# A change to a kernel

A Trainium2 kernel in raw Bass. Each change is traced through the code before it is run; then its result is given, and at the end why.

## The inputs

From the reference program:

~~~python
D_MODEL = 1024
BATCH = 1
SEQ = 2048
DEPTH = 2
HEAD_DIM = 64
BLK = 128
ROPE_THETA = 500000.0
ROT_DIM = HEAD_DIM // 4
EPS = 1e-6
SGU_GROUPS = 8
SGU_WIDTH = SGU_GROUPS * HEAD_DIM
SGU_CHUNK = 128
DIL_GROUPS = ((128, 1), (512, 4), (2048, 16))
DIL_HPG = 4
DIL_HEADS = DIL_HPG * len(DIL_GROUPS)
DIL_WIDTH = DIL_HEADS * HEAD_DIM
SWA_Q_HEADS = 16
SWA_KV_HEADS = 2
SWA_WINDOW = 128
N_GROUPS = 4
EXPERTS_PER_GROUP = 8
N_EXPERTS = N_GROUPS * EXPERTS_PER_GROUP
EXPERT_FF = 256
TOP_K = 2
MOE_BLOCK = 128
N_EVEN = (DEPTH + 1) // 2
N_ODD = DEPTH // 2
IN_EVEN = 2 * SGU_WIDTH + 3 * DIL_WIDTH
OUT_EVEN = SGU_WIDTH + DIL_HPG * HEAD_DIM
EVEN_SPLITS = (SGU_WIDTH, 2 * SGU_WIDTH, 2 * SGU_WIDTH + DIL_WIDTH, 2 * SGU_WIDTH + 2 * DIL_WIDTH)
IN_ODD = (SWA_Q_HEADS + 2 * SWA_KV_HEADS) * HEAD_DIM
OUT_ODD = SWA_Q_HEADS * HEAD_DIM
ODD_SPLITS = (SWA_Q_HEADS * HEAD_DIM, (SWA_Q_HEADS + SWA_KV_HEADS) * HEAD_DIM)
kernel_name = "hybrid_sgu_dilated_swa_sink_hmoe"
~~~

The reference program's inputs, by name, type and shape:

~~~text
x: float32 [1, 2048, 1024]
positions: int32 [1, 2048]
norm_mix: float32 [2, 1024]
norm_ffn: float32 [2, 1024]
w_in_even: float32 [1, 1024, 3328]
w_out_even: float32 [1, 768, 1024]
sgu_norm: float32 [1, 512]
sgu_w: float32 [1, 8, 128, 128]
sgu_b: float32 [1, 8, 128]
qn_dil: float32 [1, 64]
kn_dil: float32 [1, 64]
w_in_odd: float32 [1, 1024, 1280]
w_out_odd: float32 [1, 1024, 1024]
qn_swa: float32 [1, 64]
kn_swa: float32 [1, 64]
sinks: float32 [1, 16]
w_router_g: float32 [2, 1024, 4]
b_router_g: float32 [2, 4]
w_router_e: float32 [2, 4, 1024, 8]
b_router_e: float32 [2, 4, 8]
w_gate: float32 [2, 32, 1024, 256]
w_up: float32 [2, 32, 1024, 256]
w_down: float32 [2, 32, 256, 1024]
~~~

## The kernel

This version passes the check below. Parts that the changes do not touch are left out, as marked.

~~~python
import concourse.bass as bass
from concourse import mybir
from contextlib import ExitStack, contextmanager
import numpy as np
F32 = mybir.dt.float32
F32R = mybir.dt.float32r
BF16 = mybir.dt.bfloat16
I32 = mybir.dt.int32
ACT = mybir.ActivationFunctionType
ALU = mybir.AluOpType
AX = mybir.AxisListType.X
P = 128
T = 2048
D = 1024
DK = D // P
NT = T // P
HD = 64
ROT = HD // 4
# ... lines 19 to 27 left out
QUAD = 4 * HD
GROUPS, EPG = 4, 8
NE = GROUPS * EPG
FF = 256
NL = GROUPS + NE
NBMAX = 68
NEG = -1e30
BIG = 1e6
class Count:
    def __init__(self, sem, credit=0):
        self.sem, self.credit = sem, credit
class Step:
# ... lines 40 to 42 left out
    def within(self, total):
        return not isinstance(self.n, int) or self.n < total
# ... lines 45 to 51 left out
def until(eng, count, k):
    eng.wait_ge(count.sem, k + count.credit)
def alone(eng, count, k, tick):
    eng.wait_ge(count.sem, k + count.credit)
    eng.sem_inc(tick, 1)
class Chain:
    def __init__(self, eng, sem, tick=None):
        self.eng, self.sem, self.tick = eng, sem, tick
        self.base, self.n = 0, 0
    def link(self, ins):
        ins.then_inc(self.sem, 1)
        self.n += 1
        self.eng.wait_ge(self.sem, self.base + self.n)
        if self.tick is not None:
            self.eng.sem_inc(self.tick, 1)
# ... lines 67 to 69 left out
    def meet(self):
        self.eng.wait_ge(self.sem, self.base + self.n)
        if self.tick is not None:
            self.eng.sem_inc(self.tick, 1)
def looped(eng, total, u, tail, step, chain=None, per=0, head=0):
    rounds = (total - tail) // u
# ... lines 76 to 78 left out
    with eng.Fori(head, rounds) as i:
# ... lines 80 to 87 left out
    for n in range(rounds * u, total):
        step(Step(n // u, n % u, u))
def rows(ap, n):
    v = ap.rearrange("(n p) c -> n p c", p=P)
    if isinstance(n, int):
        return v[n]
    return v[bass.ds(n, 1)].rearrange("a p c -> (a p) c")
class Kernel:
# ... lines 96 to 101 left out
    def phase(self, name):
        sems = []
        with ExitStack() as s:
            def sb(n, shape, dt=F32):
                return s.enter_context(self.nc.sbuf_tensor(f"{name}_{n}", shape, dt))
            def sem(n):
                sems.append(self.nc.alloc_semaphore(name=f"{name}_{n}"))
                return sems[-1]
            yield sb, sem, s.enter_context(self.nc.Block())
        self.nc.clear_and_free_semaphores(sems)
        self.nc.all_engine_barrier()
    def build(self):
        nc = self.nc
        with self.ctx:
            keep = lambda n, shape, dt=F32: self.ctx.enter_context(nc.sbuf_tensor(n, shape, dt))
            self.ident = keep("ident", [P, P])
            self.identb = keep("identb", [P, P], BF16)
            self.masks = keep("masks", [P, 2, 3 * P], BF16)
            self.before = keep("before", [P, P], BF16)
            self.onesb = keep("onesb", [P, P], BF16)
            self.expert_w = keep("expert_w", [P, 2, DK * 2 * FF + 2 * D])
# ... lines 123 to 129 stand in the diff
            self.tick_sp = self.ctx.enter_context(nc.semaphore("tick_sp"))
            self.weights_in = [self.ctx.enter_context(nc.semaphore(f"weights_in{i}")) for i in range(8)]
            self.up_in, self.down_in = ([[self.ctx.enter_context(nc.semaphore(f"{n}{l}{i}")) for i in range(2)] for l in range(2)]
                                        for n in ("up_in", "down_in"))
            self.rope_d = self.dram("rope_d", [T, ROT])
            self.q_d = self.dram("q_d", [T, D])
            self.k_d = self.dram("k_d", [T, DW])
            self.v_d = self.dram("v_d", [T, DW])
            self.a_d = self.dram("a_d", [T, SGU])
            self.o_d = self.dram("o_d", [T, 3 * (QUAD + 8)])
            self.k1_d = self.dram("k1_d", [T, 4 * HD])
            self.v1_d = self.dram("v1_d", [T, 2 * HD])
            self.o1_d = self.dram("o1_d", [T, D])
            self.h_d = [self.dram("h_d", [T, D]), self.out]
            self.y_d = self.dram("y_d", [2 * T, D])
            self.hn_d = [self.dram(f"hn{i}_d", [T, D]) for i in range(2)]
            self.lg_d = [self.dram(f"lg{i}_d", [T, NL]) for i in range(2)]
# ... lines 147 to 151 left out
            self.pieces = {
                "gate": [(even[:, :, c:c + n], slots[:, i % 3, :, 0:n], at, n, self.weights_in[i])
                         for i, (c, at, n) in enumerate(((0, 0, 512), (512, 512, 512), (2560, 1024, 384), (2944, 1408, 384)))],
# ... lines 155 to 160 left out
            for layer in range(2):
                with nc.sbuf_tensor(f"out_w{layer}", [P, 8 * D], F32) as self.out_w:
                    NK = (6, DK)[layer]
                    self.w_out = self.out_w[:, 0:NK * D].rearrange("p (k n) -> p k n", k=NK)
# ... lines 165 to 170 left out
def setup(K):
    nc, ps = K.nc, K.ps
    with K.phase("s") as (sb, sem, block):
        pos_i = sb("pos_i", [P, NT], I32)
# ... lines 175 to 179 left out
        table = sb("table", [P, NT, ROT])
        quarter = sb("quarter", [P, 1])
        zeros = sb("zeros", [P, D])
# ... lines 183 to 186 left out
        def _(sp):
            with nc.allow_non_contiguous_dma("2048 positions, once"):
                sp.dma_start(pos_i[:, :], K.x["positions"].rearrange("a (n p) -> p (a n)", p=P)).then_inc(pos_in, 16)
            src, place, _, _, there = K.pieces["gate"][0]
            sp.dma_start(place, src).then_inc(there, 16)
            sp.wait_ge(made, 1)
            sp.dma_start(K.out[T:T + P, :], zeros[:, :]).then_inc(stored, 16)
            sp.wait_ge(sin_done, 2)
            sp.dma_start(K.rope_d.rearrange("(n p) c -> p n c", p=P), table[:, :, :]).then_inc(stored, 16)
            sp.wait_ge(stored, 32)
        @block.gpsimd
        def _(g):
# ... lines 199 to 204 left out
            for m, base in enumerate((0, -1)):
                for at, b, c, s in ((slice(0, 2 * P), base, -1, 1), (slice(0, 2 * P), P, 1, -1), (slice(2 * P, 3 * P), base, -1, 1)):
                    own_.link(g.affine_select(out=K.masks[:, m, at], in_=K.masks[:, m, at], compare_op=ALU.is_ge,
                                              fill=NEG, base=b, pattern=[[s, at.stop - at.start]], channel_multiplier=c))
# ... lines 209 to 212 left out
            g.sem_inc(made, 1)
        @block.vector
        def _(v):
# ... lines 216 to 225 left out
            own_.link(nc.vector.tensor_scalar(turns[:, :, :], ang[:, :, :], float(1 / (2 * np.pi)), magic, ALU.mult, ALU.add))
# ... lines 227 to 229 left out
            for bits in (7, 16, 25, 60):
                part = np.floor(left * 2.0 ** bits) / 2.0 ** bits if bits < 60 else left
                left -= part
                own_.link(nc.vector.scalar_tensor_tensor(rest[:, :, :], turns[:, :, :], -float(part), rest[:, :, :],
                                                         ALU.mult, ALU.add))
# ... lines 235 to 237 left out
        def _(a):
            a.wait_ge(tab, 1)
            nc.scalar.activation(table[:, :, 0:HALF], ang[:, :, :], ACT.Sin, scale=-1.0, bias=quarter[:, 0:1]).then_inc(sin_done, 1)
            nc.scalar.activation(table[:, :, HALF:ROT], rest[:, :, :], ACT.Sin).then_inc(sin_done, 1)
def project_in(K, part):
# ... lines 243 to 254 left out
    with K.phase(f"in_{part}") as (sb, sem, block):
        w = sb("w", [P, 2, DK, sum(wd for _, wd in groups)], F32R)
        xt = sb("xt", [P, 2, D])
        hnT = sb("hnT", [P, 2, 2, DK, P], F32R)
        gain = sb("gain", [P, D])
# ... lines 260 to 276 left out
        if not even:
            terms = K.out_w[:, 0:6 * D].rearrange("p (j r c) -> p j r c", j=2, r=3)
            xn = K.out_w[:, 6 * D:8 * D].rearrange("p (j c) -> p j c", j=2)
# ... lines 280 to 282 left out
        summed = Count(sem("summed"))
# ... lines 284 to 286 left out
        xn_done, roped = Count(sem("xn_done"), 2), Count(sem("roped"))
        sum_x, rms_x = Count(sem("sum_x"), 1), Count(sem("rms_x"), 2)
        sum_q, rms_q = Count(sem("sum_q")), Count(sem("rms_q"))
        sum_v, rms_v = Count(sem("sum_v")), Count(sem("rms_v"))
        turned, x_high, x_low = Count(sem("turned"), 2), Count(sem("x_high")), Count(sem("x_low"), 1)
        grp, act_out = Count(sem("grp")), Count(sem("act_out"), G)
        stored = Count(sem("stored"), nb)
        vn_done, mixed, gated = Count(sem("vn_done")), Count(sem("mixed")), Count(sem("gated"), 1)
# ... lines 295 to 297 left out
        tp = ps[:, 0:D]
# ... lines 299 to 303 left out
        def _(sp):
            def load(s):
                j, n = s.slot(2), s.n
                if even:
                    alone(sp, turned, n - 1, K.tick_sp)
                    sp.dma_start(xt[:, j, :], rows(K.x["x"].rearrange("a t c -> (a t) c"), n)).then_inc(x_in[j], 16)
                    return
                if not isinstance(n, int) or n >= 2:
                    alone(sp, summed, n - 1, K.tick_sp)
                for r, src in enumerate((K.h_d[0], K.y_d[0:T], K.y_d[T:2 * T])):
                    sp.dma_start(terms[:, j, r, :], rows(src, n)).then_inc(x_in[j], 16)
            def store_sum(s):
                alone(sp, summed, s.n + 1, K.tick_sp)
# ... lines 317 to 319 left out
            def store(s):
                issue(s)
                sp.wait_ge(st, s.n * (16 * stores) + 16 * stores)
                sp.sem_inc(stored.sem, 1)
            def issue(s):
# ... lines 325 to 336 left out
                for dup in range(2):
                    sp.dma_start(rows(K.k1_d, n).rearrange("p (h d c) -> p h d c", h=2, d=2)[:, :, dup, :],
                                 qk_[:, b, D:D + 2 * HD].rearrange("p (h c) -> p h c", h=2)).then_inc(st, 16)
# ... lines 340 to 351 left out
            sp.sem_inc(stored.sem, stored.credit)
# ... lines 353 to 355 left out
            sp.dma_start(gain[:, :], K.x["norm_mix"][layer:layer + 1].broadcast_to([P, D])).then_inc(par_in, 16)
# ... lines 357 to 366 left out
            if gating:
                for n, (src, place, _, _, there) in enumerate(pieces[1:]):
                    if n == 2:
                        sp.wait_ge(w_low, 1)
                    sp.dma_start(place, src).then_inc(there, 16)
# ... lines 372 to 380 left out
        def _(a):
            def square(s):
# ... lines 383 to 388 left out
                for half in range(2):
                    until(a, sum_x, s.n * 2 + half)
                    nc.scalar.activation(junk, xt[:, j, 512 * half:512 * (half + 1)], ACT.Square,
                                         accum_out=ssx[:, j, half:half + 1]).then_inc(sum_x.sem, 1)
            def turn_out(s):
                until(a, turned, s.n + 1)
                nc.scalar.activation(hnT[:, s.slot(2), 0, :, :], tp.rearrange("p (k c) -> p k c", k=DK), ACT.Copy).then_inc(x_high.sem, 1)
            def group_out(s, gi):
# ... lines 397 to 406 left out
                if gating:
                    nc.scalar.activation(val_[:, b, c0 - 2 * SGU:c0 - 2 * SGU + wd], bank(gi), ACT.Copy).then_inc(act_out.sem, 1)
                elif not even and gi == 2:
                    nc.scalar.activation(qk_[:, b, D:D + 2 * HD], bank(gi)[:, 0:2 * HD], ACT.Copy)
                    nc.scalar.activation(val_[:, b, :], bank(gi)[:, 2 * HD:4 * HD], ACT.Copy).then_inc(act_out.sem, 1)
                else:
                    nc.scalar.activation(qk_[:, b, c0:c0 + wd], bank(gi), ACT.Copy).then_inc(act_out.sem, 1)
# ... lines 414 to 422 left out
            a.sem_inc(act_out.sem, act_out.credit)
            a.sem_inc(sum_x.sem, sum_x.credit)
            square(Step(0, 0, 2))
            turn_out(Step(0, 0, 2))
            for _, place, c0, wd, there in pieces:
                a.wait_ge(there, 16)
                nc.scalar.activation(w[:, 0, :, c0:c0 + wd], place, ACT.Copy).then_inc(w_high, 1)
            looped(a, NT, 2, 2, step)
        @block.gpsimd
        def _(g):
            own_ = Chain(g, pool_own, K.tick)
            own_.link(g.memset(power[:, :], -0.5))
            g.sem_inc(rms_x.sem, rms_x.credit)
# ... lines 436 to 456 left out
            if gating:
# ... lines 458 to 460 left out
                g.sem_inc(power_set, 1)
# ... lines 462 to 465 left out
        def _(pe):
            def turn(s):
                until(pe, xn_done, s.n + 1)
                until(pe, x_low, s.n)
                src = xn[:, s.slot(2), :].rearrange("p (c k) -> p k c", k=DK)
                for k in range(DK):
                    last = nc.tensor.transpose(tp[:, k * P:(k + 1) * P], src[:, k, :], K.ident[:, :])
                last.then_inc(turned.sem, 1)
            def group(s, gi):
# ... lines 475 to 477 left out
                for a, b in ((0, 0), (0, 1), (1, 0)):
                    if a == 1 and gi == 0:
                        until(pe, x_low, s.n + 1)
                    for k in range(DK):
                        last = nc.tensor.matmul(bank(gi), hnT[:, s.slot(2), a, k, :], w[:, b, k, c0:c0 + wd],
                                                start=(a + b + k == 0), stop=(a == 1 and k == DK - 1))
                last.then_inc(grp.sem, 1)
# ... lines 485 to 499 left out
            pe.sem_inc(turned.sem, turned.credit)
# ... lines 501 to 510 left out
        def _(v_):
            own_ = Chain(v_, own)
            for c in (xn_done, gated, x_low):
                v_.sem_inc(c.sem, c.credit)
            v_.sem_inc(ready, 1)
            def add_terms(s):
# ... lines 517 to 521 left out
                nc.vector.tensor_tensor(xt[:, j, :], xt[:, j, :], terms[:, j, 2, :], ALU.add).then_inc(summed.sem, 1)
# ... lines 523 to 533 left out
            def square_heads(s):
# ... lines 535 to 537 left out
                nc.vector.tensor_reduce(ssq[:, :], sq[:, :].rearrange("p (h c) -> p h c", c=HD), AX, ALU.add).then_inc(sum_q.sem, 1)
            def norm_rotate(s):
# ... lines 540 to 558 left out
                v_.sem_inc(roped.sem, 1)
            def v_norm(s):
# ... lines 561 to 563 left out
                nc.vector.tensor_reduce(ssv[:, :], av[:, :], AX, ALU.add).then_inc(sum_v.sem, 1)
# ... lines 565 to 607 left out
def attend(K, layer):
# ... lines 609 to 611 left out
    R = 8 if even else 4
    U = 6
# ... lines 614 to 631 left out
    with K.phase(f"att{layer}") as (sb, sem, block):
# ... lines 633 to 635 left out
        T_ = sb("T", [P, 4, 2, P])
# ... lines 637 to 689 left out
        def _(pe):
            def turn(n):
# ... lines 692 to 697 left out
                for t in range(2):
                    last = nc.tensor.transpose(tq[:, t, :], q[:, i, j * QUAD + t * P:j * QUAD + (t + 1) * P], K.ident[:, :])
                if j == 0:
                    for t in range(2):
                        last = nc.tensor.transpose(tk[:, t, :], k[:, i, t * P:(t + 1) * P], K.ident[:, :])
                last.then_inc(turned, 1)
            def score(n):
# ... lines 705 to 709 left out
                for h in range(4):
                    lo = HD * (h % 2)
                    kp = h // 2 if even else j // 2
                    last = nc.tensor.matmul(sc[:, h % 2, h // 2, s0 * P:s1 * P].rearrange("p (s c) -> p s c", c=P),
                                            qT[lo:lo + HD, h // 2, n % 2, :], kT[lo:lo + HD, kp, s0:s1, :], start=True, stop=True)
                last.then_inc(scored, 1)
            def turn_probs(n):
                for h in range(4):
# ... lines 718 to 720 left out
                    for s in halves(n):
                        last = nc.tensor.transpose(pp[:, 2 * h + s, :], probs[:, n % 2, h, s * P:(s + 1) * P], K.ident[:, :])
                    if h % 2 == 1:
                        last.then_inc(p_turned[h // 2], 1)
            def weigh(n):
# ... lines 726 to 730 left out
                for y in range(2):
                    pe.wait_ge(p_out[y], n + 1)
                    for s in halves(n):
                        vc = c if s == slot else c - 1
                        for x in range(2):
                            h = 2 * y + x
                            at = (h if even else j // 2) * HD
                            last = nc.tensor.matmul(wp[HD * x:HD * (x + 1), y, :], v[:, vc % R, at:at + HD], probsT[:, n % 2, 2 * h + s, :],
                                                    start=(s == halves(n)[0]), stop=(s == halves(n)[-1]))
                last.then_inc(summed, 1)
            def turn_back(n):
# ... lines 742 to 744 left out
                for y in range(2):
                    last = nc.tensor.transpose(op[:, y * P:(y + 1) * P], oT[:, n % 2, y, :], K.ident[:, :])
                last.then_inc(back, 1)
# ... lines 748 to 762 left out
        def _(a):
            def turn_out(n):
# ... lines 765 to 768 left out
                if even:
                    nc.scalar.activation(T_[:, :, slot, :], tp, ACT.Copy).then_inc(turned_out, 1)
# ... lines 771 to 773 left out
                nc.scalar.activation(qT[:, :, n % 2, :], tq, ACT.Copy).then_inc(turned_out, 1)
            def exps(n):
                cols = columns(n) if even else slice(columns(n).start, SW)
                if n >= 2:
                    for half in range(2):
                        a.wait_ge(p_turned[half], n - 1)
                for h in range(4):
                    a.wait_ge(lowered, 4 * n + h + 1)
                    shift = outs[:, n % U, QUAD + h:QUAD + h + 1] if even else negm[:, n % U, h:h + 1]
                    total = outs[:, n % U, QUAD + 4 + h:QUAD + 5 + h] if even else den[:, n % U, h:h + 1]
                    nc.scalar.activation(probs[:, n % 2, h, cols], low[:, n % L, h, cols], ACT.Exp, bias=shift, scale=-1.0,
                                         accum_out=total).then_inc(exped, 1)
            def probs_out(n):
# ... lines 787 to 790 left out
                at = lambda t: t.rearrange("p (h s) c -> p h s c", s=2)[:, :, s, :]
                nc.scalar.activation(at(probsT[:, n % 2, 4:8, :]), at(pp[:, 4:8, :]), ACT.Copy).then_inc(p_out[1], 1)
# ... lines 793 to 802 left out
        def _(v_):
# ... lines 804 to 808 left out
            def lower(n):
# ... lines 810 to 818 left out
                for h in range(4):
                    if even:
                        least, start = outs[:, n % U, QUAD + h:QUAD + h + 1], 3e38
                    else:
                        least, start = negm[:, n % U, h:h + 1], sinks[:, 4 * j + h:4 * j + h + 1]
                    nc.vector.tensor_tensor_reduce(low[:, n % L, h, cols], sc[:, h % 2, h // 2, cols], mask, -SCALE, start,
                                                   ALU.add, ALU.min, least).then_inc(lowered, 1)
            def probs_out(n):
# ... lines 827 to 830 left out
                at = lambda t: t.rearrange("p (h s) c -> p h s c", s=2)[:, :, s, :]
                nc.vector.tensor_copy(at(probsT[:, n % 2, 0:4, :]), at(pp[:, 0:4, :])).then_inc(p_out[0], 1)
# ... lines 833 to 860 left out
def project_out(K, layer):
    nc, ps = K.nc, K.ps
    even = layer == 0
    NK = 6 if even else DK
    GW = QUAD + 8
    loads = 2 if even else 1
    with K.phase(f"out{layer}") as (sb, sem, block):
# ... lines 868 to 882 left out
        if even:
            m, dm, wt, wd, ds = (sb(n, [P, s, 4]) for n, s in (("m", 1), ("dm", 3), ("wt", 3), ("wd", 3), ("ds", 1)))
# ... lines 885 to 887 left out
        joined, diffed, weighed = Count(sem("joined")), Count(sem("diffed")), Count(sem("weighed"))
        w_high, w_low = sem("w_high"), sem("w_low")
        c_turned, c_high, c_low = Count(sem("c_turned")), Count(sem("c_high")), Count(sem("c_low"), 2)
        n_turned, n_out = Count(sem("n_turned")), Count(sem("n_out"))
        proj, added, sum_x, rms_x = Count(sem("proj")), Count(sem("added"), 2), Count(sem("sum_x"), 1), Count(sem("rms_x"))
        normed, routed, logged = Count(sem("normed")), Count(sem("routed")), Count(sem("logged"), 1)
        st, stored, st_lg, lg_stored = sem("st"), Count(sem("stored"), 2), sem("st_lg"), Count(sem("lg_stored"), 2)
        cp = ps[:, 0:NK * P]
        np_ = ps[:, 1024:2048]
        yp = ps[:, 2048:3072]
        rp = ps[:, 3072:3072 + NL]
        @block.sync
        def _(sp):
            sp.wait_ge(ready, 1)
            sp.dma_start(gain[:, :], K.x["norm_ffn"][layer:layer + 1].broadcast_to([P, D])).then_inc(par_in, 16)
# ... lines 903 to 908 left out
            sp.dma_start(br[:, GROUPS:NL], K.x["b_router_e"][layer:layer + 1].rearrange("a g e -> a (g e)").broadcast_to([P, NE])).then_inc(par_in, 16)
            def load_h(s):
                j, n = s.slot(2), s.n
                alone(sp, added, n - 1, K.tick_sp)
                src = K.x["x"].rearrange("a t c -> (a t) c") if even else K.h_d[0]
                sp.dma_start(ht[:, j, :], rows(src, n)).then_inc(h_in[j], 16)
# ... lines 915 to 923 left out
            def step(s):
# ... lines 925 to 928 left out
                sp.dma_start(rows(K.h_d[layer][0:T], n), h2[:, j, :]).then_inc(st, 16)
# ... lines 930 to 934 left out
                sp.sem_inc(stored.sem, 1)
                if not isinstance(n, int) or n >= 2:
                    store_lg(s.plus(-2))
            def store_lg(s):
# ... lines 939 to 941 left out
                sp.sem_inc(lg_stored.sem, 1)
            for c in (stored, lg_stored):
                sp.sem_inc(c.sem, c.credit)
# ... lines 945 to 962 left out
        def _(pe):
            def turn_cat(s):
# ... lines 965 to 970 left out
                src = cat[:, j, :].rearrange("p (c k) -> p k c", k=NK)
                for k in range(NK):
                    last = nc.tensor.transpose(cp[:, k * P:(k + 1) * P], src[:, k, :], K.ident[:, :])
                last.then_inc(c_turned.sem, 1)
            def turn_hn(s):
                until(pe, normed, s.n + 1)
                src = hn[:, s.slot(2), :].rearrange("p (c k) -> p k c", k=DK)
                for k in range(DK):
                    last = nc.tensor.transpose(np_[:, k * P:(k + 1) * P], src[:, k, :], K.ident[:, :])
                last.then_inc(n_turned.sem, 1)
            def project(s):
                until(pe, c_high, s.n + 1)
                until(pe, added, s.n)
                for half in range(2):
                    for a, b in ((0, 0), (0, 1), (1, 0)):
                        if half == 0 and a == 1:
                            until(pe, c_low, s.n + 1)
                        for k in range(NK):
                            last = nc.tensor.matmul(yp[:, 512 * half:512 * (half + 1)], catT[:, s.slot(2), a, k, :],
                                                    w[:, b, k, 512 * half:512 * (half + 1)],
                                                    start=(a + b + k == 0), stop=(a == 1 and k == NK - 1))
                last.then_inc(proj.sem, 1)
            def router(s):
                until(pe, n_out, s.n + 1)
                until(pe, logged, s.n)
                for k in range(DK):
                    last = nc.tensor.matmul(rp, hnT[:, k, :], wr[:, k, :], start=(k == 0), stop=(k == DK - 1))
                last.then_inc(routed.sem, 1)
# ... lines 999 to 1022 left out
        def _(a):
# ... lines 1024 to 1029 left out
            for half in range(2):
                at = slice(512 * half, 512 * (half + 1))
                nc.scalar.activation(w[:, 0, :, at], K.w_out[:, :, at], ACT.Copy).then_inc(w_high, 1)
            def cat_out(s):
# ... lines 1034 to 1036 left out
                nc.scalar.activation(catT[:, s.slot(2), 0, :, :], cp.rearrange("p (k c) -> p k c", k=NK), ACT.Copy).then_inc(c_high.sem, 1)
            a.sem_inc(sum_x.sem, sum_x.credit)
# ... lines 1039 to 1059 left out
        def _(v_):
            own_ = Chain(v_, own)
            for c in (c_low, added, logged):
                v_.sem_inc(c.sem, c.credit)
            v_.sem_inc(ready, 1)
            def join(s):
# ... lines 1066 to 1075 left out
                own_.link(nc.vector.tensor_tensor(ds[:, 0, :], wd[:, 0, :], wd[:, 1, :], ALU.add))
                own_.link(nc.vector.tensor_tensor(ds[:, 0, :], ds[:, 0, :], wd[:, 2, :], ALU.add))
                own_.link(nc.vector.reciprocal(ds[:, 0, :], ds[:, 0, :]))
                own_.link(nc.vector.tensor_tensor(wd[:, :, :], wt[:, :, :], ds[:, :, :].broadcast_to([P, 3, 4]), ALU.mult))
# ... lines 1080 to 1084 left out
                own_.link(nc.vector.tensor_tensor(part[:, 0, :], part[:, 0, :], part[:, 1, :], ALU.add))
                nc.vector.tensor_tensor(cat[:, j, SGU:SGU + QUAD], part[:, 0, :], part[:, 2, :], ALU.add).then_inc(joined.sem, 1)
# ... lines 1087 to 1094 left out
            def add(s):
# ... lines 1096 to 1099 left out
                nc.vector.tensor_tensor(h2[:, j, :], yp, ht[:, j, :], ALU.add).then_inc(added.sem, 1)
# ... lines 1101 to 1104 left out
            def log(s):
# ... lines 1106 to 1108 left out
                nc.vector.tensor_tensor(lg[:, j, :], rp, br[:, :], ALU.add).then_inc(logged.sem, 1)
            def step(s):
                if not isinstance(s.n, int) or s.n >= 1:
# ... lines 1112 to 1114 left out
                add(s)
                if s.plus(1).within(NT):
                    cat_out(s.plus(1))
                if not isinstance(s.n, int) or s.n >= 2:
                    log(s.plus(-2))
                if not isinstance(s.n, int) or s.n >= 1:
# ... lines 1121 to 1123 left out
            for half in range(2):
                at = slice(512 * half, 512 * (half + 1))
                v_.wait_ge(w_high, half + 1)
                nc.vector.tensor_tensor(w[:, 1, :, at], K.w_out[:, :, at], w[:, 0, :, at].bitcast(F32), ALU.subtract).then_inc(w_low, 1)
# ... lines 1128 to 1132 left out
            with v_.Fori(1, NT // 2 - 1) as i:
# ... lines 1134 to 1145 left out
def load_up(K, sp, layer, e, slot, until_free=lambda n: None):
    for n, name in enumerate(("w_gate", "w_up")):
        until_free(n)
        src = K.x[name][layer].rearrange("e (p k) f -> e p (k f)", k=DK)
        src = src[e] if isinstance(e, int) else src[bass.ds(e, 1)].rearrange("a p f -> (a p) f")
        sp.dma_start(K.expert_w[:, slot, n * DK * FF:(n + 1) * DK * FF], src).then_inc(K.up_in[layer][slot], 16)
def load_down(K, sp, layer, e, slot):
    src = K.x["w_down"][layer].rearrange("e (p k) n -> e p (k n)", k=2)
    src = src[e] if isinstance(e, int) else src[bass.ds(e, 1)].rearrange("a p n -> (a p) n")
    sp.dma_start(K.expert_w[:, slot, DK * 2 * FF:], src).then_inc(K.down_in[layer][slot], 16)
def route(K, layer):
    nc, ps = K.nc, K.ps
    with K.phase(f"route{layer}") as (sb, sem, block):
        lg = sb("lg", [P, NT, NL])
        iota4, iota32 = sb("iota4", [P, GROUPS]), sb("iota32", [P, NE])
        iota_i = sb("iota_i", [P, NE], I32)
        gm, gi, gs = sb("gm", [P, NT]), sb("gi", [P, NT]), sb("gs", [P, NT])
        gx, gone = sb("gx", [P, NT, GROUPS]), sb("gone", [P, NT, GROUPS])
        le, cand = sb("le", [P, NT, NE]), sb("cand", [P, NT, NE])
        one = sb("one", [P, 2, NT, NE])
        both = sb("both", [P, NT, NE], BF16)
        best = sb("best", [P, 2, NT])
        rank, base = sb("rank", [P, NT, NE]), sb("base", [P, NT, NE])
        e2, gate = sb("e2", [P, NT]), sb("gate", [P, 2, NT])
        count, blocks, ends, zero = (sb(n, [P, NE]) for n in ("count", "blocks", "ends", "zero"))
        count_i = sb("count_i", [P, NE], I32)
        place, place_i, low_i, high_i = sb("place", [P, 2, NT]), *(sb(n, [P, 2, NT], I32) for n in ("place_i", "low_i", "high_i"))
        low, high = sb("low", [P, 2, NT]), sb("high", [P, 2, NT])
        token = sb("token", [P, 2, NT], I32)
        token_f = sb("token_f", [P, 2, NT])
        whose = sb("whose", [P, NBMAX])
        iota_p, iota_row = sb("iota_p", [P, P], I32), sb("iota_row", [P, P])
        spare_i, spare = sb("spare_i", [P, 1], I32), sb("spare", [P, 1])
# ... lines 1179 to 1182 left out
        made, both_done, counted, placed, gathered = (sem(n) for n in
            ("made", "both_done", "counted", "placed", "gathered"))
        table = ps[:, 1024:1024 + 3 * NBMAX].rearrange("p (f b) -> p f b", f=3)
        wide4, wide32 = [P, NT, GROUPS], [P, NT, NE]
        pre = ps[:, 0:NT * NE].rearrange("p (n e) -> p n e", n=NT)
        tot = ps[:, 512:512 + NT * NE].rearrange("p (n e) -> p n e", n=NT)
# ... lines 1189 to 1192 left out
        def _(g):
            g.iota(iota_i[:, :], pattern=[[1, NE]], base=0, channel_multiplier=0).then_inc(made, 1)
            for k in range(2):
                g.iota(token[:, k, :], pattern=[[P, NT]], base=k * T if layer == 0 else 0, channel_multiplier=1).then_inc(made, 1)
            g.iota(iota_p[:, :], pattern=[[1, P]], base=0, channel_multiplier=0).then_inc(made, 1)
            g.iota(spare_i[:, :], pattern=[[0, 1]], base=2 * T if layer == 0 else T, channel_multiplier=1).then_inc(made, 1)
# ... lines 1199 to 1205 left out
        def _(pe):
            pe.wait_ge(both_done, 1)
            flat = both[:, :, :].rearrange("p n e -> p (n e)")
            nc.tensor.matmul(ps[:, 0:NT * NE], K.before[:, :], flat, start=True, stop=True)
            nc.tensor.matmul(ps[:, 512:512 + NT * NE], K.onesb[:, :], flat, start=True, stop=True).then_inc(counted, 1)
            pe.wait_ge(placed, 1)
            for n in range(2 * NT):
                last = nc.tensor.matmul(table, at_row[:, n, :], at_block[:, n, :, :], start=(n == 0), stop=(n == 2 * NT - 1))
            last.then_inc(gathered, 1)
        @block.vector
        def _(v):
# ... lines 1217 to 1234 left out
            do(V.scalar_tensor_tensor(gx[:, :, :], gx[:, :, :], BIG, i4, ALU.mult, ALU.add))
# ... lines 1236 to 1242 left out
            do(V.tensor_scalar(gone[:, :, :], gone[:, :, :], -NEG, NEG, ALU.mult, ALU.add))
            do(V.tensor_tensor(leg, leg, go, ALU.add))
            for k in range(2):
                do(V.tensor_reduce(best[:, k, :], le[:, :, :], AX, ALU.max))
                do(V.tensor_tensor(cand[:, :, :], le[:, :, :], bc(best[:, k, :], wide32), ALU.is_lt))
                do(V.scalar_tensor_tensor(cand[:, :, :], cand[:, :, :], BIG, i32, ALU.mult, ALU.add))
                do(V.tensor_reduce(gi[:, :], cand[:, :, :], AX, ALU.min))
                do(V.tensor_tensor(one[:, k, :, :], i32, bc(gi[:, :], wide32), ALU.is_equal))
                if k == 0:
                    do(V.scalar_tensor_tensor(le[:, :, :], one[:, 0, :, :], 2 * NEG, le[:, :, :], ALU.mult, ALU.add))
            V.tensor_tensor(both[:, :, :], one[:, 0, :, :], one[:, 1, :, :], ALU.add).then_inc(both_done, 1)
            V.tensor_tensor(e2[:, :], best[:, 1, :], best[:, 0, :], ALU.subtract).then_inc(exp_in, 1)
            v.wait_ge(exp_out, 2)
            do(V.tensor_reduce(gs[:, :], gx[:, :, :], AX, ALU.add))
            do(V.tensor_scalar(best[:, 0, :], e2[:, :], 1.0, None, ALU.add))
            do(V.tensor_tensor(gs[:, :], gs[:, :], best[:, 0, :], ALU.mult))
            do(V.reciprocal(gate[:, 0, :], gs[:, :]))
            do(V.tensor_tensor(gate[:, 1, :], gate[:, 0, :], e2[:, :], ALU.mult))
            v.wait_ge(counted, 1)
            do(V.memset(base[:, 0, :], 0.0))
            for n in range(1, NT):
                do(V.tensor_tensor(base[:, n, :], base[:, n - 1, :], tot[:, n - 1, :], ALU.add))
            do(V.tensor_tensor(count[:, :], base[:, NT - 1, :], tot[:, NT - 1, :], ALU.add))
            do(V.tensor_tensor(rank[:, :, :], base[:, :, :], pre, ALU.add))
            do(V.tensor_scalar(count_i[:, :], count[:, :], float(P - 1), None, ALU.add))
            do(V.tensor_scalar(count_i[:, :], count_i[:, :], 7, None, ALU.arith_shift_right))
            do(V.tensor_scalar(blocks[:, :], count_i[:, :], 1.0, None, ALU.max))
# ... lines 1270 to 1275 stand in the diff
            for k in range(2):
                do(V.tensor_tensor(one[:, k, :, :], one[:, k, :, :], rank[:, :, :], ALU.mult))
                do(V.tensor_reduce(place[:, k, :], one[:, k, :, :], AX, ALU.add))
            do(V.tensor_copy(place_i[:, :, :], place[:, :, :]))
            do(V.tensor_scalar(low_i[:, :, :], place_i[:, :, :], P - 1, None, ALU.bitwise_and))
            do(V.tensor_scalar(high_i[:, :, :], place_i[:, :, :], 7, None, ALU.arith_shift_right))
            do(V.tensor_copy(low[:, :, :], low_i[:, :, :]))
            do(V.tensor_copy(high[:, :, :], high_i[:, :, :]))
            lows, highs, gates = (t[:, :, :].rearrange("p k n -> p (k n)") for t in (low, high, gate))
            rows_, blocks_ = [P, 2 * NT, P], [P, 2 * NT, NBMAX]
            own_.mark(V.tensor_tensor(at_row[:, :, :], iota_row[:, :].unsqueeze(1).broadcast_to(rows_),
                                      lows.unsqueeze(2).broadcast_to(rows_), ALU.is_equal))
            do(V.tensor_tensor(at_block[:, :, 0, :], iota_row[:, 0:NBMAX].unsqueeze(1).broadcast_to(blocks_),
                               highs.unsqueeze(2).broadcast_to(blocks_), ALU.is_equal))
            for k in range(2):
                at = slice(k * NT, (k + 1) * NT)
                own_.mark(V.tensor_tensor(at_block[:, at, 1, :], at_block[:, at, 0, :],
                                          token_f[:, k, :].unsqueeze(2).broadcast_to([P, NT, NBMAX]), ALU.mult))
            do(V.tensor_tensor(at_block[:, :, 2, :], at_block[:, :, 0, :], gates.unsqueeze(2).broadcast_to(blocks_), ALU.mult))
            v.sem_inc(placed, 1)
            v.wait_ge(gathered, 1)
            do(V.tensor_copy(found[:, :, :], table))
            own_.mark(V.memset(K.gates[:, 0:1], 0.0))
            own_.mark(V.tensor_copy(K.gates[:, 1:1 + NBMAX], found[:, 2, :]))
            do(V.tensor_scalar(found[:, 0, :], found[:, 0, :], -1.0, 1.0, ALU.mult, ALU.add))
            do(V.scalar_tensor_tensor(found[:, 1, :], found[:, 0, :], spare[:, 0:1], found[:, 1, :], ALU.mult, ALU.add))
            if layer == 0:
                do(V.tensor_scalar(whose[:, :], found[:, 1, :], float(T), -float(T), ALU.is_ge, ALU.mult))
                own_.mark(V.tensor_tensor(K.who[:, :], found[:, 1, :], whose[:, :], ALU.add))
            else:
                own_.mark(V.tensor_copy(K.who[:, :], found[:, 1, :]))
            do(V.tensor_copy(K.where[:, :], found[:, 1, :]))
def experts(K, layer):
    nc, ps = K.nc, K.ps
    GU, EW = DK * 2 * FF, DK * 2 * FF + 2 * D
    PIECE = 1024
    GU_PIECES, D_PIECES = GU // PIECE, (EW - GU) // PIECE
    with K.phase(f"moe{layer}") as (sb, sem, block):
        xg = sb("xg", [P, D])
# ... lines 1315 to 1324 stand in the diff
        up, act_done, hid_done = Count(sem("up")), Count(sem("act_done")), Count(sem("hid_done"), 1)
        h_turned, h_high, h_low, down = Count(sem("h_turned")), Count(sem("h_high")), Count(sem("h_low")), Count(sem("down"), 1)
        y_out, cleared = Count(sem("y_out")), sem("cleared")
        gup = ps[:, 0:2 * FF]
# ... lines 1329 to 1338 stand in the diff
                    e = i * 2 + j
                    m0 = 0 if is_first and j == 0 else end_of(eng, e)
                    first_block(i, j, m0, not (is_first and j == 0), not (is_last and j == 1))
                    end = end_of(eng, e + 1)
                    with eng.If(end > m0 + 1):
                        with eng.Fori(m0 + 1, end) as m:
                            block(i, j, m)
            pair(0, True, False)
            with eng.Fori(1, NE // 2 - 1) as i:
                pair(i, False, False)
            pair(NE // 2 - 1, False, True)
        @block.sync
        def _(sp):
            def load(i, j):
                if not (isinstance(i, int) and i == 0 and j == 0):
                    alone(sp, Count(d_low), (i * 2 + j) * D_PIECES, K.tick_sp)
                    load_down(K, sp, layer, i * 2 + j + 1, 1 - j)
                load_up(K, sp, layer, i * 2 + j + 2, j, lambda n: alone(
                    sp, Count(gu_low), (i * 2 + j) * GU_PIECES + (n + 1) * GU_PIECES // 2, K.tick_sp))
            for j in range(2):
                load(0, j)
            with sp.Fori(1, NE // 2 - 1) as i:
                for j in range(2):
                    load(i, j)
            alone(sp, Count(d_low), (NE - 2) * D_PIECES, K.tick_sp)
            load_down(K, sp, layer, NE - 1, 1)
            if layer == 0:
                sp.wait_ge(gu_low, NE * GU_PIECES)
                sp.wait_ge(d_low, NE * D_PIECES)
# ... lines 1368 to 1418 stand in the diff
            def product(out, left, right, K_, terms):
                for a, b in terms:
                    for k in range(K_):
                        last = nc.tensor.matmul(out, left[:, a, k, :], right(b, k), start=(a + b + k == 0),
# ... lines 1423 to 1429 stand in the diff
                last.then_inc(x_turned.sem, 1)
            def raise_(m, j):
                wgu = parts[:, j, :, 0:GU].rearrange("p h (s k f) -> p h k s f", s=2, k=DK)
                until(pe, x_high, m + 1)
                until(pe, hid_done, m)
                product(gup, xT, lambda h, k: wgu[:, h, k, :, :], DK, ((0, 0), (0, 1)))
                until(pe, x_low, m + 1)
                product(gup, xT, lambda h, k: wgu[:, h, k, :, :], DK, ((1, 0),)).then_inc(up.sem, 1)
            def turn_hid(m):
                until(pe, hid_done, m + 1)
                src = hid[:, :].rearrange("p (c k) -> p k c", k=2)
                for k in range(2):
                    last = nc.tensor.transpose(hp[:, k * P:(k + 1) * P], src[:, k, :], K.ident[:, :])
                last.then_inc(h_turned.sem, 1)
            def lower(m, j):
                wd = parts[:, j, :, GU:EW].rearrange("p h (k n) -> p h k n", k=2)
                until(pe, h_high, m + 1)
                until(pe, y_out, m + 1)
                for terms in (((0, 0), (0, 1)), ((1, 0),)):
                    if terms[0][0] == 1:
                        until(pe, h_low, m + 1)
                    for half in range(2):
                        last = product(yp[:, 512 * half:512 * (half + 1)], hidT,
                                       lambda h, k: wd[:, h, k, 512 * half:512 * (half + 1)], 2, terms)
                last.then_inc(down.sem, 1)
            def first_block(i, j, m, behind, ahead):
                if behind:
# ... lines 1457 to 1460 left out
                if behind:
# ... lines 1462 to 1469 left out
            pe.sem_inc(down.sem, down.credit)
            turn_x(0)
            in_turn(pe, first_block, block_)
            total = end_of(pe, NE)
            turn_hid(total - 1)
            pe.wait_ge(d_low, NE * D_PIECES)
            lower(total - 1, 1)
        @block.scalar
        def _(a):
            def split_up(j, pieces):
                for n in pieces:
                    at = slice(n * PIECE, (n + 1) * PIECE)
                    nc.scalar.activation(parts[:, j, 0, at], K.expert_w[:, j, at], ACT.Copy).then_inc(gu_high, 1)
            def split_down(i, j):
                a.wait_ge(K.down_in[layer][j], i * 16 + 16)
                for n in range(GU_PIECES, GU_PIECES + D_PIECES):
                    at = slice(n * PIECE, (n + 1) * PIECE)
                    nc.scalar.activation(parts[:, j, 0, at], K.expert_w[:, j, at], ACT.Copy).then_inc(d_high, 1)
            def x_out(m):
                until(a, x_turned, m + 1)
                nc.scalar.activation(xT[:, 0, :, :], xp.rearrange("p (k c) -> p k c", k=DK), ACT.Copy).then_inc(x_high.sem, 1)
            def act(m):
                until(a, up, m + 1)
# ... lines 1493 to 1501 stand in the diff
                    act(m - 1)
                if ahead:
                    a.wait_ge(K.up_in[layer][nj], ni * 32 + 32)
                    split_up(nj, (0,))
                x_out(m)
                if ahead:
                    split_up(nj, (1,))
                if behind:
                    y_scaled(m - 2)
                split_down(i, j)
                if ahead:
                    split_up(nj, range(2, GU_PIECES))
            def block_(i, j, m):
                act(m - 1)
                x_out(m)
                y_scaled(m - 2)
            a.wait_ge(K.up_in[layer][0], 32)
            split_up(0, range(GU_PIECES))
            in_turn(a, first_block, block_)
            total = end_of(a, NE)
# ... lines 1522 to 1527 stand in the diff
            def rest(j, n, done):
                at = slice(n * PIECE, (n + 1) * PIECE)
                nc.vector.tensor_tensor(parts[:, j, 1, at], K.expert_w[:, j, at], parts[:, j, 0, at].bitcast(F32),
                                        ALU.subtract).then_inc(done, 1)
            def split_up(i, j, pieces):
                for n in pieces:
                    v.wait_ge(gu_high, i * (2 * GU_PIECES) + (j * GU_PIECES + n + 1))
                    rest(j, n, gu_low)
            def split_down(i, j):
                for n in range(D_PIECES):
                    v.wait_ge(d_high, i * (2 * D_PIECES) + (j * D_PIECES + n + 1))
# ... lines 1539 to 1552 left out
            def first_block(i, j, m, behind, ahead):
                ni, nj = i + j, 1 - j
                if behind:
# ... lines 1556 to 1559 left out
                if behind:
# ... lines 1561 to 1572 left out
            total = end_of(v, NE)
            hidden(total - 1)
            hid_out(total - 1)
# ... lines 1576 to 1578 left out
def kernel(**inputs):
# ... lines 1580 to 1587 left out
    out = nc.dram_tensor("out", (T + P, D), F32, kind="ExternalOutput").ap()
    Kernel(nc, ins, out).build()
    r = run_bass_kernel_spmd(nc, [arrays], core_ids=[0])
    return r.results[0]["out"][0:T].reshape(1, T, D)
~~~

## The check

Each version is built for the chip and then run in the instruction-level simulator with its race detector on. The run must end, and the outputs must be finite and agree with the reference within bounds. A version can fail by a data race, a semaphore race, a deadlock, NaN or inf, wrong values, a read of memory that it has not written, or a refusal by the build. The simulator fills memory that was never written with NaN and refuses most reads of bytes that still belong to an earlier tile.

## Change 1, to the kernel above

~~~diff
--- before.py
+++ after.py
@@ -123,7 +123,7 @@
             self.who = keep("who", [P, NBMAX], I32)
             self.where = keep("where", [P, NBMAX], I32)
             self.gates = keep("gates", [P, 1 + NBMAX])
-            self.ends_i = keep("ends_i", [1, NE + 1], I32)
+            self.ends_i = keep("ends_i", [1, NE + 2], I32)
             self.ps = self.ctx.enter_context(nc.psum_tensor("ps", [P, 4096], F32))
             self.tick = self.ctx.enter_context(nc.semaphore("tick_pool"))
             self.tick_pe = self.ctx.enter_context(nc.semaphore("tick_pe"))
@@ -1270,6 +1270,8 @@
             do(V.tensor_tensor_scan(ends[:, :], blocks[:, :], zero[:, :], 0.0, ALU.add, ALU.add))
             do(V.memset(K.ends_i[:, 0:1], 0))
             do(V.tensor_copy(K.ends_i[:, 1:NE + 1], ends[0:1, :]))
+            do(V.tensor_scalar(K.ends_i[:, NE + 1:NE + 2], ends[0:1, NE - 1:NE], -1.0, None, ALU.add))
+            do(V.tensor_scalar(K.ends_i[:, NE + 1:NE + 2], K.ends_i[:, NE + 1:NE + 2], 1, None, ALU.arith_shift_right))
             do(V.tensor_tensor(ends[:, :], ends[:, :], blocks[:, :], ALU.subtract))
             do(V.scalar_tensor_tensor(rank[:, :, :], ends[:, :].unsqueeze(1).broadcast_to(wide32), float(P), rank[:, :, :],
                                       ALU.mult, ALU.add))
@@ -1315,10 +1317,11 @@
         xT = sb("xT", [P, 2, DK, P], F32R)
         silu, hid = sb("silu", [P, FF]), sb("hid", [P, FF])
         hidT = sb("hidT", [P, 2, 2, P], F32R)
-        y = sb("y", [P, D])
-        who, where = sb("who", [P, 1], I32), sb("where", [P, 1], I32)
+        y = sb("y", [P, 2, D])
+        who, where = sb("who", [P, 1], I32), sb("where", [P, 2], I32)
         parts = sb("parts", [P, 2, 2, EW], F32R)
-        gathered_s, scattered_s = sem("gathered"), sem("scattered")
+        gathered, scattered = Count(sem("gathered")), [sem("scattered0"), sem("scattered1")]
+        y_free = Count(sem("y_free"), 3)
         who_set, where_set = Count(sem("who_set")), Count(sem("where_set"))
         x_turned, x_high, x_low = Count(sem("x_turned")), Count(sem("x_high")), Count(sem("x_low"))
         gu_high, gu_low, d_high, d_low = (sem(n) for n in ("gu_high", "gu_low", "d_high", "d_low"))
@@ -1329,10 +1332,11 @@
         xp = ps[:, 512:512 + D]
         hp = ps[:, 1536:1536 + 2 * P]
         yp = ps[:, 2048:2048 + D]
-        lim = dict(min_val=1, max_val=64)
-        def end_of(eng, at):
+        def end_of(eng, at, least=1, most=64):
             src = K.ends_i[0:1, at:at + 1] if isinstance(at, int) else K.ends_i[0:1, bass.ds(at, 1)]
-            return eng.value_load(src, **lim)
+            return eng.value_load(src, min_val=least, max_val=most)
+        def half(t, m):
+            return t[:, m % 2, :] if isinstance(m, int) else t[:, bass.ds(m % 2, 1), :].rearrange("p a c -> p (a c)")
         def in_turn(eng, first_block, block):
             def pair(i, is_first, is_last):
                 for j in range(2):
@@ -1368,51 +1372,56 @@
                 sp.dma_start(K.w_in_odd, K.x["w_in_odd"].rearrange("a (p k) n -> p (a k) n", k=DK)).then_inc(K.weights_in[5], 16)
         @block.gpsimd
         def _(g):
+            def column(table, m):
+                return table[:, m:m + 1] if isinstance(m, int) else table[:, bass.ds(m, 1)]
             def aim(m):
-                nc.gpsimd.tensor_copy(who[:, :], K.who[:, m:m + 1] if isinstance(m, int) else K.who[:, bass.ds(m, 1)]).then_inc(who_set.sem, 1)
+                nc.gpsimd.tensor_copy(who[:, :], column(K.who, m)).then_inc(who_set.sem, 1)
                 alone(g, who_set, m + 1, K.tick)
-            def gather(m):
+            def gather():
                 nc.gpsimd.indirect_dma_start(xg[:, :], None, K.hn_d[layer],
                                              bass.IndirectOffsetOnAxis(ap=who[:, :], axis=0),
-                                             bounds_check=T - 1, oob_is_err=False).then_inc(gathered_s, 16)
-            def scatter(m):
-                g.wait_ge(scattered_s, m * 16 + 32)
-                g.sem_inc(K.tick, 1)
-                nc.gpsimd.tensor_copy(where[:, :], K.where[:, bass.ds(m, 1)]).then_inc(where_set.sem, 1)
-                alone(g, where_set, m + 1, K.tick)
-                alone(g, y_out, m + 2, K.tick)
+                                             bounds_check=T - 1, oob_is_err=False).then_inc(gathered.sem, 16)
+            def fetch(m):
+                alone(g, gathered, m * 16 + 16, K.tick)
+                aim(m + 1)
+                alone(g, x_turned, m + 1, K.tick)
+                gather()
+            def scatter(q, s, behind=True):
+                k = q * 2 + s
+                if behind:
+                    g.wait_ge(scattered[1 - s], q * 16 + 16 * s)
+                    g.sem_inc(K.tick, 1)
+                    g.sem_inc(y_free.sem, 1)
+                nc.gpsimd.tensor_copy(where[:, s:s + 1], column(K.where, k)).then_inc(where_set.sem, 1)
+                alone(g, where_set, k + 1, K.tick)
+                alone(g, y_out, k + 2, K.tick)
                 if layer == 0:
-                    g.indirect_dma_start(K.y_d, bass.IndirectOffsetOnAxis(ap=where[:, :], axis=0), y[:, :], None,
-                                         bounds_check=2 * T - 1, oob_is_err=False).then_inc(scattered_s, 16)
+                    g.indirect_dma_start(K.y_d, bass.IndirectOffsetOnAxis(ap=where[:, s:s + 1], axis=0), y[:, 1 - s, :], None,
+                                         bounds_check=2 * T - 1, oob_is_err=False).then_inc(scattered[s], 16)
                 else:
-                    g.indirect_dma_start(K.out, bass.IndirectOffsetOnAxis(ap=where[:, :], axis=0), y[:, :], None,
-                                         compute_op=ALU.add).then_inc(scattered_s, 16)
+                    g.indirect_dma_start(K.out, bass.IndirectOffsetOnAxis(ap=where[:, s:s + 1], axis=0), y[:, 1 - s, :], None,
+                                         compute_op=ALU.add).then_inc(scattered[s], 16)
+            g.sem_inc(y_free.sem, y_free.credit)
             g.memset(xg[:, :], 0.0).then_inc(cleared, 1)
             g.wait_ge(cleared, 1)
             aim(0)
-            gather(0)
-            for n in range(2):
-                g.dma_start(where[:, :], K.where[:, 0:1]).then_inc(scattered_s, 16)
-                g.wait_ge(scattered_s, 16 * (n + 1))
-            g.wait_ge(gathered_s, 16)
-            aim(1)
-            until(g, x_turned, 1)
-            gather(1)
-            g.wait_ge(gathered_s, 32)
-            aim(2)
-            until(g, x_turned, 2)
-            gather(2)
-            total = end_of(g, NE)
-            with g.Fori(1, total) as m:
-                alone(g, Count(gathered_s), m * 16 + 32, K.tick)
-                aim(m + 2)
-                alone(g, x_turned, m + 2, K.tick)
-                gather(m + 2)
-                scatter(m - 1)
-            scatter(total - 1)
-            g.wait_ge(gathered_s, total * 16 + 32)
-            g.sem_inc(K.tick, 1)
-            g.wait_ge(scattered_s, total * 16 + 32)
+            gather()
+            for m in range(2):
+                fetch(m)
+            for s in range(2):
+                fetch(2 + s)
+                scatter(0, s, s == 1)
+            last = end_of(g, NE + 1, NE // 2 - 1, 31)
+            with g.Fori(1, last) as q:
+                for s in range(2):
+                    fetch(q * 2 + (2 + s))
+                    scatter(q, s)
+            for s in range(2):
+                scatter(last, s)
+            for s in range(2):
+                g.wait_ge(scattered[s], last * 16 + 16)
+                g.sem_inc(K.tick, 1)
+            g.wait_ge(gathered.sem, last * 32 + 48)
             g.sem_inc(K.tick, 1)
         @block.tensor
         def _(pe):
@@ -1423,7 +1432,7 @@
                                                 stop=(a == 1 and k == K_ - 1))
                 return last
             def turn_x(m):
-                pe.wait_ge(gathered_s, m * 16 + 16)
+                until(pe, gathered, m * 16 + 16)
                 src = xg[:, :].rearrange("p (c k) -> p k c", k=DK)
                 for k in range(DK):
                     last = nc.tensor.transpose(xp[:, k * P:(k + 1) * P], src[:, k, :], K.ident[:, :])
@@ -1493,9 +1502,9 @@
                 nc.scalar.activation(silu[:, :], gup[:, 0:FF], ACT.Silu).then_inc(act_done.sem, 1)
             def y_scaled(m):
                 until(a, down, m + 1)
-                a.wait_ge(scattered_s, m * 16 + 32)
+                until(a, y_free, m - 1)
                 column = K.gates[:, m + 1:m + 2] if isinstance(m, int) else K.gates[:, bass.ds(m + 1, 1)]
-                nc.scalar.activation(y[:, :], yp, ACT.Copy, scale=column).then_inc(y_out.sem, 1)
+                nc.scalar.activation(half(y, m + 1), yp, ACT.Copy, scale=column).then_inc(y_out.sem, 1)
             def first_block(i, j, m, behind, ahead):
                 ni, nj = i + j, 1 - j
                 if behind:
@@ -1522,6 +1531,7 @@
             act(total - 1)
             y_scaled(total - 2)
             y_scaled(total - 1)
+            a.sem_inc(y_out.sem, 1)
         @block.vector
         def _(v):
             v.sem_inc(hid_done.sem, hid_done.credit)
~~~

### Trace

1. The hunks, in order.
- `ends_i` grows from `[1, NE + 1]` to `[1, NE + 2]`.
- `route`: two `tensor_scalar` writes put `(ends[NE-1] - 1) >> 1` in column 33.
- `experts` buffers: `y` becomes `[P, 2, D]` and `where` `[P, 2]`. `scattered` becomes a pair of semaphores, `gathered` a Count, and `y_free` (credit 3) is new.
- `end_of` gains bounds; `half(t, m)` picks a half of `y`.
- Pool: `fetch`/`scatter` are rewritten, the loop runs in pairs of blocks, and the dummy `where` DMAs go.
- PE: `turn_x` waits through `until(pe, gathered, ...)`.
- ACT: `y_scaled` waits on `y_free`, writes `half(y, m + 1)`, and one `a.sem_inc(y_out.sem, 1)` is appended at the end.

2. Column 33. The first new line reads `ends[0:1, NE - 1:NE]` after the scan and before `ends` has `blocks` subtracted, so it holds the total. For total 32 it gives 31 >> 1 = 15; for 64 it gives 63 >> 1 = 31. These match `end_of(g, NE + 1, NE // 2 - 1, 31)`. Both lines go through `do`, and the second is an int32 shift like the one on `count_i`. The column is written before Pool loads it.

3. Space: does the extra 4 KiB of `y` fit?
- Expert phase: `parts` 98304, `expert_w` 49152, `xT` 8192, `y` 8192, `xg` 4096, `silu` and `hid` 2048, `hidT` 2048, `who`/`where` 12.
- Kept: `masks` 1536, `ident` 512, three bf16 squares 768, `who`/`where` 544, `gates` 276, `ends_i` 136.
- The sum is 175816 bytes against about 212992 (208 KiB). The printed tiles fit.

4. Fetch counts. Pool runs `fetch(0)` to `fetch(3)`, then 2q+2 and 2q+3 up to 2·last+1. `fetch(m)` waits gathered ≥ 16m+16, which is gather m complete, then aims m+1, waits `x_turned` ≥ m+1 and gathers m+1. Overwriting `who` follows the gather that read it, and overwriting `xg` follows its transpose.
- The old loop's last wait needed `x_turned` = total+1, so that many turns exist.
- Total 33: last = 16, final fetch 33 needs `x_turned` ≥ 34 = total+1. Total 32: last = 15, final fetch 31 needs 32. Neither starves.
- The last gather is 2·last+2, making 2·last+3 gathers, and 16 times that is `last * 32 + 48`. This closes exactly.

5. `y_free`: can `y_scaled(m)` overwrite a half still being scattered? `y_scaled(m)` writes half (m+1)%2, last read by scatter m−2, and waits `y_free` ≥ m−1+3 = m+2.
- scatter(1) waits `scattered[0]` ≥ 16 and raises `y_free` to 4; scatter(2) waits `scattered[1]` ≥ 16 and raises it to 5. In general scatter k gives 3+k after scatter k−1 has landed.
- m = 2 needs 4, hence scatter(0) has landed; m = 10 needs 12, so k = 9 and scatter(8) has landed. The increments follow a Pool wait, so order holds.
- m = −1 needs 1 and m = 1 needs 3, both met by the credit.
- The last, m = total−1, needs total+1, given by scatter(total−2). That scatter needs `y_out` ≥ total, available from `y_scaled(total-2)`. No cycle.

6. Halves and `where`. scatter k reads `y[:, 1 - s, :]`, half (k+1)%2, the half written by `y_scaled(k)`. `where[:, s]` is rewritten by scatter k+2, after scatter k+1 waited for scatter k. Final waits of `last * 16 + 16` on each semaphore match last+1 scatters per parity.

7. The extra scatter. Total even gives scatters 0 to total−1. Total odd gives one more, k = total: with 33, k = 33 aims at an unused column. `found` there yields spare rows: 2T+p is over the bound 2T−1 in layer 0, and T+p falls within `out`'s spare 128 rows in layer 1. Its `y` half is finite. It waits `y_out` ≥ total+2.

8. `y_out` increments. `lower(m)` waits `y_out` ≥ m+1 with no credit, and `block_` at m = 1 calls `y_scaled(-1)`. So `y_scaled` runs for −1 to total−1, giving total+1 increments. The appended `a.sem_inc(y_out.sem, 1)` makes total+2, so an odd total does not hang. The count agrees.

9. Is the appended increment ordered after the last activation? The end of the ACT block reads:
`y_scaled(total - 2)`
`y_scaled(total - 1)`
`a.sem_inc(y_out.sem, 1)`
Each activation carries `.then_inc(y_out.sem, 1)`, which fires on completion. No ACT wait stands between the last activation and the `sem_inc`. The Trainium skill's PSUM page states that a semaphore op executes on the sequencer, which waits only for earlier instructions to be dispatched, so its increment can fire while the engine instruction is in flight.

10. Consequence with total 32. scatter(31) waits `y_out` ≥ 33. After `y_scaled(30)` completes the value is 32. `y_scaled(31)` is dispatched, and the sequencer then performs `sem_inc`: the value becomes 33 while `y_scaled(31)` is still writing half 0. scatter(31) reads `y[:, 0, :]`. Total 33 is the same: scatter(32) waits 34, which either increment can supply. Does another wait protect it? The scatter's other waits are on `scattered[1 - s]` and `where_set`, neither tied to this activation. PE gives nothing later. The suspicion stands, in both parities and both layers.

11. Among the other sequencer increments printed, credits at block starts precede any waiter's ambiguity, and `K.tick` and `y_free` follow waits. `v.sem_inc(placed, 1)` follows a `do`, the chained form. Only the new ACT one follows an unwaited producer of the same semaphore.

12. Weighing. Capacity, loop bounds, halves and `y_free` all close. The open fault is the wait for total+1 on `y_out`, which either of two unordered increments can meet; the early read of `y` is its consequence. A detector should report the semaphore race first, with a data race on `y` as the second reading. The forecast is a failure by semaphore race.

Verdict before the run: it fails with a semaphore race (chance of passing: 14 in 100).

### Result

The version failed with a semaphore race.

~~~text
SemaphoreRace: Pool (I-7767) waits for semaphore $139 moe0_y_out >= 48, which can be met by Activation (I-9312) (incremented it to 48) and also by Activation (I-9313) (incremented it to 49): on hardware the wait may pass after either.
~~~

## Trying a fix

Steps 9 and 10 found this fault. At total 47, I-9312 is likely `y_scaled(total - 1)` raising `moe0_y_out` to 48, and I-9313 the appended `a.sem_inc(y_out.sem, 1)` raising it to 49; `scatter(46)` waits for 48. The `sem_inc` must follow that activation's completion.

~~~diff
--- before.py
+++ after.py
@@ -1532,4 +1532,5 @@
             y_scaled(total - 2)
             y_scaled(total - 1)
+            until(a, y_out, total + 1)
             a.sem_inc(y_out.sem, 1)
         @block.vector
~~~

`y_scaled` runs for -1 to total-1, so `until(a, y_out, total + 1)` is met without the appended increment and cannot hang if step 8's count holds. The `sem_inc` then follows every increment that Pool's wait for total+1 counts, and an odd total still reaches total+2. No tile or semaphore is added. The remaining risk is a second fault hidden in the paired scatters, or in layer 1, which the run had not reached. Chance of passing: 87 in 100.

The patched version passed the check.

The pass confirms the missing order in the simulator; the patched version was not run on a chip. The patch cures the fault: the increment now comes after the activation's completion. No part of the change is undone. The printed lines show no second place to mend.

## Why change 1 failed

The Trainium skill's PSUM page decides it: a sequencer increment waits only for earlier instructions to be dispatched, so it can land while the activation runs. An uncounted increment is safe when ordered after the wait or after the increments counted; this one had neither. Before the change only activations raised `y_out` in the printed lines, each on completion. By that page a chip could store stale or half-written rows (not run).

The trace in hindsight. Steps 9 and 10 decided it, and they hold: the unwaited `sem_inc` after the last activation, and a scatter whose wait either increment can meet. The worked totals of 32 and 33 carry over to the run's 47.

Recounted and agreeing: 175816 bytes, 2·last+3 gathers, `y_free` 3+k, and total+1 activation increments. The patched version adds only one wait, so its pass shows that the buffers, loop counts, halves and `y_free` waits raise no fault in the simulator for the totals that it ran. Steps 2 and 11 rest partly on left-out lines, since the definition of `do` and several neighbours of `sem_inc` are not printed. Step 12's second reading, the early read of `y`, goes away with the same wait.

To carry over. When a change adds an increment to a semaphore that other instructions also raise, look at each `wait_ge` that does not count it but that it can also meet: the increment must be ordered after that wait, or after the increments that the wait counted. A bare `sem_inc` behind an engine instruction is not ordered after that instruction's completion unless a wait or an explicit drain puts it there.
